# A change to a kernel

A Trainium2 kernel in raw Bass. Each change is traced through the code before it is run; then its result is given, and at the end why.

## The inputs

From the reference program:

~~~python
D_MODEL = 1024
BATCH = 1
SEQ = 1024
DEPTH = 2
GRID_W = 64
EPS = 1e-6
A_HEADS = 8
A_HEAD_DIM = D_MODEL // 16
A_WIDTH = A_HEADS * A_HEAD_DIM
CONV_WIDTH = 3
B_GROUPS = 4
B_GROUP_DIM = D_MODEL // 8
B_WIDTH = B_GROUPS * B_GROUP_DIM
EVEN_IN = 4 * A_WIDTH + 2 * B_WIDTH
EVEN_MIX = A_WIDTH + B_WIDTH
HEAD_DIM = 128
N_HEADS = D_MODEL // HEAD_DIM
N_KV_HEADS = N_HEADS // 4
Q_WIDTH = N_HEADS * HEAD_DIM
KV_WIDTH = N_KV_HEADS * HEAD_DIM
ODD_IN = 2 * Q_WIDTH + 2 * KV_WIDTH
ROPE_THETA = 10000.0
Q_BLOCK = 128
N_EVEN = (DEPTH + 1) // 2
N_ODD = DEPTH // 2
DEPTH_2 = 1
D_MIX = 2 * D_MODEL
D_POOL = D_MIX // 2
D_MLSTM = D_MIX - D_POOL
POOL_WINDOWS = (2, 4, 8, 16)
N_POOL_GROUPS = len(POOL_WINDOWS)
POOL_GROUP_DIM = D_POOL // N_POOL_GROUPS
N_HEADS_2 = 4
HEAD_DIM_2 = D_MLSTM // N_HEADS_2
QKV_BLOCK = 4
N_QKV_BLOCKS = D_MLSTM // QKV_BLOCK
CONV_WIDTH_2 = 5
CHUNK = 128
N_DIRS = 2
NEG_INF = -1e30
_drawn_inputs = setup_inputs
def setup_inputs(seed=0):
    out = dict(first_inputs(seed))
    for name, value in second_inputs(seed + 1).items():
        if name != "x":
            out[name + "_2"] = value
    return out
def setup_inputs(seed=0):
    import zlib
    import numpy as np
    out = dict(_drawn_inputs(seed))
    spreads = {}
    factors = {'norm_odd': 8.0, 'q_gain': 8.0, 'k_gain': 8.0, 'conv_b_2': 4.996}
    for name, (base, spread) in spreads.items():
        noise = np.random.default_rng([zlib.crc32(name.encode()), seed]).standard_normal(out[name].shape)
        drawn = base * np.exp(spread * noise) if base else spread * noise
        out[name] = __import__('jax').numpy.asarray(drawn.astype(out[name].dtype))
    for name, factor in factors.items():
        out[name] = (out[name] * factor).astype(out[name].dtype)
    return out
~~~

## The kernel

This version passes the check below. Parts that the changes do not touch are left out, as marked.

~~~python
from contextlib import ExitStack
import numpy as np
import concourse.bass as bass
from concourse import mybir
P = 128
S = 1024
D = 1024
KT = D // P
HALF = 512
EPS = 1e-6
F32 = mybir.dt.float32
F32R = mybir.dt.float32r
# ... lines 13 to 17 left out
HEADS, KV_HEADS = 8, 2
# ... lines 19 to 22 left out
PAD = 8
MH = 4
MD = 256
VE = MD + 1
CH = S // P
NDIR = 2
# ... lines 29 to 31 left out
BASE = np.cumsum([0, EVEN_IN, EVEN_OUT, ODD_IN, ODD_OUT, SEC_IN, SEC_OUT]).tolist()
# ... lines 33 to 41 left out
def linker(eng, step):
    count = {}
    def link(instruction, semaphore=None):
        semaphore = step if semaphore is None else semaphore
        instruction.then_inc(semaphore, 1)
        count[id(semaphore)] = count.get(id(semaphore), 0) + 1
        eng.wait_ge(semaphore, count[id(semaphore)])
    def signal(semaphore):
        eng.sem_inc(semaphore, 1)
        count[id(semaphore)] = count.get(id(semaphore), 0) + 1
    return link, signal
def build(nc, x_t, weight_units, channel_params, ident_in, dft_d, dft_s, rope, edge, masks, block_mask,
          qkv_blocks, gate_w, gate_b, pool_w, reset_mask, out):
    ctx = ExitStack()
    with ctx:
        def sem(name):
            return ctx.enter_context(nc.semaphore(name))
# ... lines 59 to 81 left out
        ones = keep("ones", [P, P])
# ... lines 83 to 94 left out
        phase_start = at[0]
# ... lines 96 to 114 left out
        q_hi = keep("q_hi", [P, 2, S], F32R)
        q_lo = keep("q_lo", [P, 2, S], F32R)
# ... lines 117 to 124 left out
        sz_q = keep("sz_q", [P, 2, S])
        q_raw = keep("q_raw", [P, 2, S])
        sq_b = keep("sq_b", [P, S])
        rstd_b = keep("rstd_b", [P, S])
# ... lines 129 to 148 left out
        pw_sb = keep("pw_sb", [P, 2, 2, MD])
# ... lines 150 to 159 left out
        k_tok = keep("k_tok", [P, 2, CH, MD])
        bm_b = keep("bm_b", [P, NDIR, S])
        state = keep("state", [P, NDIR, 2, VE])
        num_a = keep("num_a", [P, NDIR, VE])
        assert at[0] <= phase_start
        h_tok = [nc.alloc_sbuf_tensor_at(f"h_tok{h}", [P, CH, MD], F32, offset=phase_start + 8 * h * (S + 4))
                 for h in range(MH)]
        at[0] = phase_start + 4 * KT * (2 * S + 4)
        bd = keep("bd", [P, 3, KT, P])
        blocks_e = keep("blocks_e", [P, 3, KT, 4])
        bmask_e = keep("bmask_e", [P, 32])
        mask_sb = keep("mask_sb", [P, NDIR, P])
        g_tok = keep("g_tok", [P, CH, 32])
        decay_b = keep("decay_b", [P, 2 * MH, CH])
        small = keep("small", [P, NDIR, 4])
# ... lines 175 to 195 left out
        out_e = keep("out_e", [P, 2, S])
        mz_sb = keep("mz_sb", [P, 2, S])
        at[0] = op_start
        o_hi = keep("o_hi", [P, 2 * KT, S], F32R)
        assert at[0] == phase_start
        xf = keep("xf", [P, KT, S])
        o_lo = keep("o_lo", [P, 2 * KT, S], F32R)
# ... lines 203 to 205 left out
        pair = [ctx.enter_context(nc.psum_tensor(f"pair{i}", [P, S], F32)) for i in range(2)]
        aux = ctx.enter_context(nc.psum_tensor("aux", [P, 4 * HALF], F32))
# ... lines 208 to 214 left out
        pair_free = [sem(f"pair_free{i}") for i in range(2)]
# ... lines 216 to 222 left out
        y_made = sem("y_made")
# ... lines 224 to 228 left out
        qsq, qstat, qrstd, qr_ready = sem("qsq"), sem("qstat"), sem("qrstd"), sem("qr_ready")
        raw_ready = sem("raw_ready")
        qhi_ready, q_ready = sem("qhi_ready"), sem("q_ready")
        bg_done, bg_free = sem("bg_done"), sem("bg_free")
# ... lines 233 to 249 left out
        bm_loaded, bm_ready = sem("bm_loaded"), sem("bm_ready")
        prep_done, prep_act, ones_made = sem("prep_done"), sem("prep_act"), sem("ones_made")
# ... lines 252 to 257 stand in the diff
        JOBS = BASE[5] + KT
        def job_of(unit):
# ... lines 260 to 264 left out
        OP0 = {"even": 0, "y1": KT, "odd": 2 * KT, "y2": 3 * KT, "in": 4 * KT, "y3": 5 * KT}
        UNIT0 = {"even": BASE[0], "y1": BASE[1], "odd": BASE[2], "y2": BASE[3], "in": BASE[4], "y3": BASE[5]}
        Y0 = {"y1": 0, "y2": KT, "y3": 2 * KT}
        Y_DRAM = {"y1": y1_dram, "y2": y2_dram, "y3": y3_dram}
        THROUGH = {"y1": KT - 2, "y2": KT - 1, "y3": 2 * KT - 2}
        STORED = {"y1": (0, 0), "y2": (3, 3), "y3": (7, 6)}
        def stored(layer, n):
            return 16 * (STORED[layer][n % 2] + n // 2 + 1)
        def back(layer, k):
# ... lines 274 to 279 stand in the diff
        @block.sync
        def _(sp):
# ... lines 282 to 288 left out
            def store_y(layer, n, buf):
                if n < THROUGH[layer]:
                    sp.wait_ge(y_made, Y0[layer] + n + 1)
                    sp.dma_start(Y_DRAM[layer][n], buf[:, n % 2, :]).then_inc(y_stored[n % 2], 16)
            def load_y(layer, k, buf, slots):
                sp.wait_ge(y_stored[k % 2], stored(layer, k))
                if k >= slots:
                    sp.wait_ge(op_ready, OP0[layer] + k - slots + 1)
# ... lines 297 to 306 left out
            for j in range(AB):
# ... lines 308 to 310 left out
                if j == 2:
                    sp.wait_ge(op_ready, KT)
                    for k in range(THROUGH["y1"]):
# ... lines 314 to 318 left out
            sp.wait_ge(op_ready, OP0["odd"] + KT)
            sp.wait_ge(x_stored, 16 * KT)
            sp.dma_start(rope_sb[:, :, :], rope).then_inc(rope_in, 16)
            for h in range(HEADS):
# ... lines 323 to 329 stand in the diff
                    for k in range(KT):
                        sp.dma_start(xc[:, k, :], x1_dram[k]).then_inc(x_loaded[k], 16)
            weights_to(BASE[3] + 4)
            sp.wait_ge(op_ready, OP0["y2"] + KT)
# ... lines 334 to 355 left out
            sp.wait_ge(y_made, Y0["y3"] + KT)
# ... lines 357 to 388 left out
            def load_bm(h):
                if h >= 1:
                    sp.wait_ge(wt_made, NDIR * h)
# ... lines 392 to 394 left out
            def load_mz(h):
                for t in range(2):
                    if h >= 1:
                        sp.wait_ge(y_made, Y0["y3"] + KT + 2 * h + t - 1)
# ... lines 399 to 405 left out
            for h in range(MH):
                if h + 1 < MH:
                    load_bm(h + 1)
                else:
                    sp.wait_ge(prep_done, 8 * MH)
                    sp.wait_ge(y_made, Y0["y3"] + KT + 2 * (MH - 2))
# ... lines 412 to 424 left out
            for k in range(KT):
                sp.wait_ge(op_ready, OP0["y3"] + max(q for q in range(THROUGH["y3"]) if q % KT == k) + 1)
                sp.dma_start(xf[:, k, :], x2_dram[k]).then_inc(x_loaded[k], 16)
            sp.wait_ge(op_ready, OP0["y3"] + 2 * KT)
# ... lines 429 to 431 left out
            for k in range(KT):
                sp.wait_ge(out_made, k + 1)
                sp.dma_start(out[k], xf[:, k, :]).then_inc(out_stored[k % 2], 16)
# ... lines 435 to 437 left out
        def _(pool):
# ... lines 439 to 450 left out
            for h in range(MH):
                pool.wait_ge(bm_loaded, 32 * (h + 1))
                for d in range(NDIR):
                    rows = bm_b[:, d, :].rearrange("p (c s) -> p c s", c=CH)
                    pool.tensor_tensor(rows, rows, mask_sb[:, d, :].unsqueeze(1).broadcast_to([P, CH, P]),
                                       ALU.add).then_inc(bm_ready, 1)
# ... lines 457 to 459 left out
        def _(pe):
            def unit(u, job, hi, lo, layer, kt0=0, wait_operand=False, first=True, last=True):
                pe.wait_ge(w_split, u + 1)
                if first and job >= 2:
                    pe.wait_ge(pair_free[job % 2], job // 2)
                acc = pair[job % 2]
                for k in range(KT):
                    if wait_operand:
                        pe.wait_ge(op_ready, OP0[layer] + kt0 + k + 1)
# ... lines 469 to 485 left out
            def fft_channels(j):
# ... lines 487 to 491 left out
                else:
                    pe.wait_ge(y_made, 2 * j - 1)
# ... lines 494 to 521 left out
            def v_transpose(g):
# ... lines 523 to 525 left out
                for t in range(QT):
                    mm = pe.transpose(aux[:, 2 * HALF + t * P:2 * HALF + (t + 1) * P],
                                      prob[:, g, t * P:(t + 1) * P], ident[:, :])
                mm.then_inc(vtr_done, 1)
            for g in range(KV_HEADS):
# ... lines 531 to 535 left out
                else:
                    pe.wait_ge(qrstd, g)
                for half in range(2):
                    cols = slice(half * HALF, (half + 1) * HALF)
# ... lines 540 to 554 stand in the diff
                    for n, (w, x) in enumerate(((wh, op_hi), (wh, op_lo), (wl, op_hi))):
                        mm = pe.matmul(bank, w, x[:, k, cols], start=(k == 0 and n == 0),
                                       stop=(k == KT - 1 and n == 2))
                if part == 1:
# ... lines 559 to 571 stand in the diff
                b = (t % 2) * S
                g = h // GROUP
                rows = slice(i * P, (i + 1) * P)
                for n, (a, k) in enumerate(((q_hi, k_hi), (q_hi, k_lo), (q_lo, k_hi))):
                    for half in range(2):
                        cols = slice(half * HALF, (half + 1) * HALF)
                        mm = pe.matmul(aux[:, b + half * HALF:b + (half + 1) * HALF],
                                       a[:, h % 2, rows], k[:, g, cols],
                                       start=(n == 0), stop=(n == 2))
                mm.then_inc(s_done, 1)
            def turn(t):
                pe.wait_ge(p_ready, t + 1)
# ... lines 584 to 590 stand in the diff
                mm.then_inc(t_done, 1)
            def weigh_values(m):
                pe.wait_ge(pt_ready, 2 * m + 2)
# ... lines 594 to 596 left out
                for k in range(QT):
                    for n, (v, p) in enumerate(((v_hi, pt_hi), (v_hi, pt_lo), (v_lo, pt_hi))):
# ... lines 599 to 624 stand in the diff
            pe.wait_ge(yq_done, 4 * HEADS)
            for e in range(KT):
                unit(BASE[3] + e, BASE[3] + e, op_hi, op_lo, "y2", wait_operand=(e == 0))
                if e == 1:
                    pe.wait_ge(bdt_ready, 3 * KT)
                    for i in range(3 * KT):
                        t, which = i // 3, i % 3
                        pos = (t if which < 2 else KT + t) * 16
                        mm = pe.matmul(aux[:, pos:pos + 16], bdt[:, i, :], gw_sb[:, which * KT + t, :],
                                       start=(which != 1), stop=(which != 0))
# ... lines 635 to 656 left out
            for g in range(4):
                for i in range(4):
# ... lines 659 to 661 left out
                    if i >= 2:
# ... lines 663 to 665 left out
                        if 2 * g + m >= 1:
                            pe.wait_ge(y_made, Y0["y3"] + 2 * g + m)
# ... lines 668 to 681 left out
            pe.wait_ge(pair_free[(BASE[5] - 1) % 2], (BASE[5] - 1) // 2 + 1)
            pe.wait_ge(pair_free[(BASE[5] - 2) % 2], (BASE[5] - 2) // 2 + 1)
            def prepare(h, n):
                if h == 0 and n >= 2:
                    pe.wait_ge(prep_act, n - 1)
                if h >= 1 and n >= 1:
                    pe.wait_ge(prep_act, 8 * h + n)
# ... lines 689 to 695 stand in the diff
                        cols = slice(half * HALF, (half + 1) * HALF)
                        mm = pe.matmul(o[:, cols], bd[:, n // 2, 2 * h + n % 2, :],
                                       c_rows[:, 2 * h + n % 2, cols], start=True, stop=True)
                else:
                    for c in range(4):
                        chunk = 4 * (n % 2) + c
                        for i in range(2):
# ... lines 703 to 706 left out
                            mm = pe.matmul(o[:, c * MD + i * P:c * MD + (i + 1) * P], x,
# ... lines 708 to 725 left out
            for h in range(MH):
                for m in range(NDIR * CH):
# ... lines 728 to 731 left out
                    if m == 0:
                        pe.wait_ge(wt_made, NDIR * (h + 1))
                    if g >= 2:
                        pe.wait_ge(h_done, g - 1)
                    mm = pe.matmul(pair[0][:, d * HALF:d * HALF + VE], kw_t[:, h % 2, d, c * P:(c + 1) * P],
                                   v_tok[:, h % 2, c, :], start=True, stop=True)
                    if n >= 1:
                        pe.wait_ge(state_ready, NDIR * ((CH - 1) * h + n - 1) + d + 1)
# ... lines 740 to 744 left out
                    if n < CH - 1:
# ... lines 746 to 748 left out
                        for i in range(2):
                            o = aux[:, 2 * HALF + i * HALF:2 * HALF + i * HALF + VE]
                            mm = pe.matmul(o, k_w[:, d, i * P:(i + 1) * P], v_tok[:, h % 2, c, :],
                                           start=True, stop=True)
                        mm.then_inc(upd_done, 1)
# ... lines 754 to 756 left out
                        head_scores(h + 1)
                    if h >= 1 and m in TURN_AT:
# ... lines 759 to 771 stand in the diff
                         wait_operand=(e == 0), first=(i == 0), last=(i == 1))
            norm_stats(3, acc_f, aux[:, 0:S])
        @block.scalar
        def _(act):
            link, signal = linker(act, act_step)
            def norm_squares(n, x, sq, acc, x0=None):
                for k in range(KT):
                    if x0 is None:
# ... lines 780 to 794 left out
            def y_hi(layer, k, src, hi):
# ... lines 796 to 798 left out
                else:
                    act.wait_ge(y_made, Y0[layer] + k + 1)
# ... lines 801 to 805 left out
            for j in range(AB):
# ... lines 807 to 821 left out
                link(act.activation(spec[:, :, :].rearrange("p a b -> p (a b)"), aux[:, :],
                                     ACT.Copy), spec_ready)
                wait_job(act, u + 3)
                if j >= 1:
                    act.wait_ge(y_made, 2 * j - 1)
                link(act.activation(sz_b[:, :], pair[(u + 3) % 2][:, :], ACT.Silu), szb_ready)
                signal(pair_free[(u + 3) % 2])
# ... lines 829 to 831 left out
                link(act.activation(y_a[:, 1, :], pair[(u + 5) % 2][:, :], ACT.Silu), sza_ready)
                signal(pair_free[(u + 5) % 2])
            for k in range(KT):
                y_hi("y1", k, stage_y[:, k, :] if k < THROUGH["y1"] else y_a[:, k % 2, :], op_hi)
            act.wait_ge(op_ready, OP0["y1"] + KT)
            norm_squares(1, xa, sq_a, acc_a, 0)
            norm_rstd(2, aux[:, 0:S], rstd_a)
            act.wait_ge(unit_done, BASE[2])
# ... lines 840 to 860 stand in the diff
            whole = slice(0, S)
            for g in range(KV_HEADS):
                u = BASE[2] + 2 * g
                wait_job(act, u)
                raw(g, pair[u % 2][:, :], whole)
                signal(pair_free[u % 2])
                u = BASE[2] + 2 * g + 1
# ... lines 868 to 879 stand in the diff
                u = BASE[2] + 4 + 2 * h
                if c == 0:
# ... lines 882 to 897 stand in the diff
                    act.wait_ge(bg_done, 2 * h + 2)
                    if h >= 2:
# ... lines 900 to 906 stand in the diff
            def gate_silu(h):
                link(act.activation(sz_q[:, h % 2, :], sz_q[:, h % 2, :], ACT.Silu), szq_ready)
            def exponentials(t):
# ... lines 910 to 912 left out
                link(act.activation(prob[:, t % 2, :], aux[:, (t % 2) * S:(t % 2 + 1) * S], ACT.Exp,
                                     bias=stat_b[:, t % 2, 0:1], scale=SCORE_SCALE,
                                     accum_out=stat_b[:, t % 2, 1:2]), exp_done)
            def turned(t):
# ... lines 917 to 919 left out
                link(act.activation(pt_hi[:, :, (t % 2) * P:(t % 2 + 1) * P],
                                     pair[0][:, :].rearrange("p (k q) -> p k q", k=QT),
# ... lines 922 to 929 stand in the diff
            z_half(0, 1)
            for t in range(QT * HEADS):
# ... lines 932 to 943 stand in the diff
                    z_half(h + 1, i // 2 - 2)
                if i == 0:
                    gate_silu(h)
                if not beside and i >= 1:
                    y_hi("y2", i - 1, q_raw[:, (i - 1) % 2, :], op_hi)
# ... lines 949 to 955 left out
            act.wait_ge(op_ready, OP0["in"] + KT)
# ... lines 957 to 969 left out
            for g in range(4):
# ... lines 971 to 983 left out
                for i in range(2):
# ... lines 985 to 987 left out
                    if n >= 1:
                        act.wait_ge(y_made, Y0["y3"] + n)
# ... lines 990 to 1012 left out
            for t in range(KT):
                u = BASE[4] + 24 + t
                wait_job(act, u)
                if t < 2:
                    act.wait_ge(y_stored[t], stored("y3", KT - 2 + t))
# ... lines 1018 to 1025 left out
            def take(h, n):
                act.wait_ge(prep_done, 8 * h + n + 1)
                if h >= 2 and n == 0:
                    act.wait_ge(ab_done, NDIR * CH * (h - 1))
                    act.wait_ge(upd_done, NDIR * (CH - 1) * (h - 1))
                    act.wait_ge(kw_ready, NDIR * (CH - 1) * (h - 1))
                src = aux[:, S:2 * S] if h == 0 and n % 2 else aux[:, 0:S]
# ... lines 1033 to 1038 left out
                else:
                    act.wait_ge(ones_made, 1)
                    dst = v_tok[:, b, chunks, 0:MD]
                    src = src.rearrange("p (c d) -> p c d", c=4)
                link(act.activation(dst, src, ACT.Copy), prep_act)
            def decayed(h, q):
# ... lines 1045 to 1047 left out
                if c == 0:
                    act.wait_ge(bm_ready, NDIR * h + d + 1)
# ... lines 1050 to 1061 left out
            for q in range(NDIR * CH):
                decayed(0, q)
            for h in range(MH):
                for m in range(NDIR * CH):
                    d = m % 2
                    g = NDIR * CH * h + m
                    act.wait_ge(ab_done, g + 1)
                    if g >= 2:
                        act.wait_ge(h_done, g - 1)
                    link(act.activation(num_a[:, d, :], pair[0][:, d * HALF:d * HALF + VE],
                                         ACT.Copy), acp_ready)
                    if h + 1 < MH and PREP_AT <= m < PREP_AT + 8:
                        take(h + 1, m - PREP_AT)
                    if h >= 1 and m == 0:
                        head_factor(h - 1)
                    if h + 1 < MH and 2 <= m < 10:
# ... lines 1078 to 1084 stand in the diff
            norm_rstd(5, aux[:, 0:S], rstd_f)
        @block.vector
        def _(dve):
            link, signal = linker(dve, dve_step)
            def low_part(lo, full, hi, done):
                link(dve.tensor_tensor(lo, full, hi, ALU.subtract), done)
            def norm_apply(n, x, stage, rstd, gain, hn0, op0):
                dve.wait_ge(rstd_ready, n + 1)
                for k in range(KT + 1):
                    if k < KT:
                        link(dve.scalar_tensor_tensor(out=stage[:, k % 2, :], in0=x[:, k, :], scalar=gain(k),
                                               in1=rstd[:, :], op0=ALU.mult, op1=ALU.mult), hn_ready)
                    if k >= 1:
                        low(k - 1, stage[:, (k - 1) % 2, :], op0)
            def low(k, full, op0, hi=None, lo=None):
                dve.wait_ge(hi_ready, op0 + k + 1)
                low_part((op_lo if lo is None else lo)[:, k, :], full,
                         (op_hi if hi is None else hi)[:, k, :], op_ready)
# ... lines 1103 to 1174 left out
            def add_residual(unit0, k, x):
                job = unit0 + k
                wait_job(dve, job)
                link(dve.tensor_tensor(x[:, k, :], pair[job % 2][:, :], x[:, k, :], ALU.add), x_done)
                signal(pair_free[job % 2])
# ... lines 1180 to 1184 left out
            norm_apply(1, xa, stage_a, rstd_a, lambda k: col("norm_odd", k), KT, OP0["odd"])
            dve.wait_ge(x_stored, 16 * KT)
            dve.wait_ge(op_ready, OP0["odd"] + KT)
            dve.wait_ge(rope_in, 16)
            def rotate(r, gain, cols):
                dve.wait_ge(raw_ready, r + 1)
                for n in range(2):
                    link(dve.scalar_tensor_tensor(out=q_raw[:, n, cols], in0=q_raw[:, n, cols],
# ... lines 1193 to 1216 stand in the diff
                    dve.wait_ge(exp_done, t - 1)
                link(dve.reduce_max(stat_b[:, t % 2, 2:3], aux[:, (t % 2) * S:(t % 2 + 1) * S], AX.X))
                link(dve.tensor_scalar(stat_b[:, t % 2, 0:1], stat_b[:, t % 2, 2:3], -SCORE_SCALE, None,
                                ALU.mult), neg_ready)
            def normalise(t):
                dve.wait_ge(exp_done, t + 1)
                link(dve.reciprocal(stat_b[:, t % 2, 3:4], stat_b[:, t % 2, 1:2]))
                link(dve.tensor_scalar(prob[:, t % 2, :], prob[:, t % 2, :], stat_b[:, t % 2, 3:4], None,
                                ALU.mult), p_ready)
            def turned_low(t):
                dve.wait_ge(pt_hi_ready, t + 1)
                cols = slice((t % 2) * P, (t % 2 + 1) * P)
                low_part(pt_lo[:, :, cols], pair[0][:, :].rearrange("p (k q) -> p k q", k=QT),
                         pt_hi[:, :, cols], pt_ready)
            def gate_values(n):
# ... lines 1232 to 1237 left out
                cols = slice(m * 2 * P, (m + 1) * 2 * P)
                link(dve.tensor_tensor(y_b[:, h % 2, cols], pair[1][:, HALF:HALF + 2 * P],
                                sz_q[:, h % 2, cols], ALU.mult), yq_done)
                if m == 3:
# ... lines 1242 to 1248 stand in the diff
            for t in range(QT * HEADS):
                h, i = t // QT, t % QT
                beside = h + 1 < HEADS
                if t + 1 < QT * HEADS:
                    normalise(t + 1)
                turned_low(t)
                if t + 2 < QT * HEADS:
                    maxima(t + 2)
                if t >= 2 and t % 2 == 0:
# ... lines 1258 to 1265 stand in the diff
            low(KT - 1, y_b[:, (KT - 1) % 2, :], OP0["y2"])
            dve.wait_ge(consts_d, 80)
            def block_diagonal(dst, blocks, mask, done=None):
                link(dve.tensor_tensor(dst.rearrange("p (m o) -> p m o", o=4),
                                       blocks.unsqueeze(1).broadcast_to([P, 32, 4]),
                                       mask[:, :].unsqueeze(2).broadcast_to([P, 32, 4]), ALU.mult), done)
# ... lines 1272 to 1286 left out
            dve.wait_ge(op_ready, OP0["in"] + KT)
# ... lines 1288 to 1306 left out
            for g, w in enumerate(WINDOWS):
                left = (w - 1) // 2
                right = w - 1 - left
                for i in range(2):
                    n = 2 * g + i
                    dve.wait_ge(px_ready, n + 1)
                    src, length, span, b = pool_pad[:, :], S + 2 * PAD, 1, 0
                    while span < w:
# ... lines 1315 to 1317 left out
                        src, b, span = conv_acc[:, b, :], 1 - b, 2 * span
# ... lines 1319 to 1328 left out
                for i in range(2):
# ... lines 1330 to 1332 left out
                    if n >= 2:
                        dve.wait_ge(y_stored[n % 2], stored("y3", n - 2))
# ... lines 1335 to 1384 left out
            def weigh_scores(h, d):
                dve.wait_ge(st_done, h + 1)
                dve.wait_ge(e_ready, NDIR * CH * h + CH * (d + 1))
                link(dve.tensor_tensor(kw_t[:, h % 2, d, :], aux[:, 0:S], bm_b[:, d, :], ALU.mult), wt_made)
            def weigh_keys(h, m):
# ... lines 1390 to 1396 left out
                if ks >= 2:
                    dve.wait_ge(upd_done, ks - 1)
# ... lines 1399 to 1401 left out
            def finish(h, m):
# ... lines 1403 to 1407 left out
                if n < CH - 1:
                    dve.wait_ge(upd_done, ks + 1)
# ... lines 1410 to 1416 left out
                dve.wait_ge(acp_ready, g + 1)
                num = num_a[:, d, :]
                if n >= 1:
                    dve.wait_ge(ab_done, g + 1)
                    link(dve.scalar_tensor_tensor(out=num, in0=pair[1][:, d * HALF:d * HALF + VE],
                                                scalar=g_tok[:, c, 8 + r:9 + r], in1=num,
                                                op0=ALU.mult, op1=ALU.add))
                link(dve.tensor_scalar(small[:, d, 2:3], num[:, MD:VE], -1.0, g_tok[:, c, 24 + r:25 + r],
                                     ALU.mult, ALU.max))
                link(dve.tensor_tensor(small[:, d, 0:1], small[:, d, 2:3], num[:, MD:VE], ALU.max))
                link(dve.reciprocal(small[:, d, 1:2], small[:, d, 0:1]))
                if n < CH // 2:
                    link(dve.tensor_scalar(h_tok[h][:, c, :], num[:, 0:MD], small[:, d, 1:2], None,
                                    ALU.mult), h_done)
                else:
                    link(dve.scalar_tensor_tensor(out=h_tok[h][:, c, :], in0=num[:, 0:MD],
                                           scalar=small[:, d, 1:2], in1=h_tok[h][:, c, :],
                                           op0=ALU.mult, op1=ALU.add), h_done)
                    link(dve.bn_stats(bn6[:, c, :], h_tok[h][:, c, :]))
            def norm_step(h, c):
                if c == 0:
                    dve.wait_ge(rh_ready, h + 1)
                link(dve.tensor_scalar(h_tok[h][:, c, :], h_tok[h][:, c, :], bn2[:, c, 0:1],
# ... lines 1440 to 1453 stand in the diff
                weigh_scores(0, d)
            for h in range(MH):
                weigh_keys(h, 0)
                for m in range(NDIR * CH):
                    if m + 1 < NDIR * CH:
                        weigh_keys(h, m + 1)
                    finish(h, m)
                    if h + 1 < MH and 0 <= m - WEIGHTS_AT < NDIR:
# ... lines 1462 to 1478 stand in the diff
                link(dve.scalar_tensor_tensor(out=xf[:, k, :], in0=xf[:, k, :], scalar=col("final_norm", k),
                                       in1=rstd_f[:, :], op0=ALU.mult, op1=ALU.mult))
            for k in range(KT):
                add_residual(BASE[5], k, xf)
# ... lines 1483 to 1486 left out
            for k in range(KT):
                link(dve.scalar_tensor_tensor(out=xf[:, k, :], in0=xf[:, k, :], scalar=col("norm_out", k),
                                       in1=rstd_f[:, :], op0=ALU.mult, op1=ALU.mult), out_made)
def _tables():
# ... lines 1491 to 1493 left out
    scale = 1.0 / np.sqrt(S * P)
# ... lines 1495 to 1522 left out
def _units(w, blocks):
    out = []
    for b in blocks:
        cols, k0 = b if isinstance(b, tuple) else (b, 0)
        part = w[k0 * P:(k0 + KT) * P][:, cols]
# ... lines 1528 to 1583 left out
~~~

## The check

Each version is built for the chip and then run in the instruction-level simulator with its race detector on. The run must end, and the outputs must be finite and agree with the reference within bounds. A version can fail by a data race, a semaphore race, a deadlock, NaN or inf, wrong values, a read of memory that it has not written, or a refusal by the build. The simulator fills memory that was never written with NaN and refuses most reads of bytes that still belong to an earlier tile.

## Change 1, to the kernel above

~~~diff
--- before.py
+++ after.py
@@ -252,6 +252,7 @@
         st_done, e_ready, wt_made, ab_done = sem("st_done"), sem("e_ready"), sem("wt_made"), sem("ab_done")
         kw_ready, upd_done, state_ready, acp_ready, h_done = (
             sem("kw_ready"), sem("upd_done"), sem("state_ready"), sem("acp_ready"), sem("h_done"))
+        ht_read = sem("ht_read")
         bn_ready, rh_ready, ln_done, ht_done = sem("bn_ready"), sem("rh_ready"), sem("ln_done"), sem("ht_done")
         mz_in = [sem(f"mz_in{i}") for i in range(2)]
         out_made, out_stored = sem("out_made"), [sem(f"out_stored{i}") for i in range(2)]
@@ -274,6 +275,11 @@
             before = {"y1": 0, "y2": int(k < THROUGH["y1"]),
                       "y3": int(k % KT < THROUGH["y1"]) + int(k % KT < THROUGH["y2"])}[layer]
             return 16 * (before + k // KT + 1)
+        def side_bank(h, n):
+            if h >= 1:
+                return pair[1][:, 0:HALF]
+            return (pair[1][:, 0:HALF], pair[1][:, HALF:S], aux[:, 0:HALF], aux[:, HALF:S],
+                    pair[0][:, 0:HALF], pair[0][:, HALF:S])[n]
         PREP_AT, SCORES_AT, WEIGHTS_AT, LN_AT, TURN_AT = 1, 9, 10, 2, (12, 14)
         ROWS_AT = 3
         block = ctx.enter_context(nc.Block())
@@ -323,7 +329,7 @@
                 weights_to(min(BASE[2] + 11 + 2 * h, BASE[3] + 3))
                 store_y("y2", h, y_b)
                 if h == HEADS - 2:
-                    sp.wait_ge(q_ready, KV_HEADS + 2 * HEADS)
+                    sp.wait_ge(q_ready, KV_HEADS + HEADS)
                     for k in range(THROUGH["y2"]):
                         load_y("y2", k, q_raw, 2)
                     sp.wait_ge(s_done, QT * HEADS)
@@ -540,15 +546,14 @@
                     mm = pe.matmul(aux[:, cols], ones[:, :], sq_b[:, cols], start=True, stop=True)
                 mm.then_inc(qstat, 1)
                 v_transpose(g)
-            bank = pair[1][:, 0:HALF]
             def piece(h, which, c, part):
                 u = BASE[2] + 4 + 2 * h + which
                 cols = slice(c * HALF, (c + 1) * HALF)
+                bank = side_bank(h, 4 * which + c)
                 if part == 0:
                     pe.wait_ge(w_split, u + 1)
-                    n = 6 * h + (2 * c if which == 0 else 4 + c)
-                    if n >= 1:
-                        pe.wait_ge(bg_free, n)
+                    if h >= 1:
+                        pe.wait_ge(bg_free, 6 * h + 4 * which + c)
                 for k in range(4 * part, 4 * part + 4):
                     wh = w_hi[:, u % 2, k * P:(k + 1) * P]
                     wl = w_lo[:, u % 2, k * P:(k + 1) * P]
@@ -559,13 +564,16 @@
                     mm.then_inc(bg_done if c == 0 else unit_done, 1)
             def q_stats(h, c):
                 pe.wait_ge(qsq, KV_HEADS + 2 * h + c + 1)
-                pe.wait_ge(bg_free, 6 * h + 2 * c + 1)
-                pe.matmul(bank, ones[:, :], sq_b[:, c * HALF:(c + 1) * HALF],
+                if h >= 1:
+                    pe.wait_ge(bg_free, 6 * h + 2 + c)
+                else:
+                    pe.wait_ge(qrstd, KV_HEADS)
+                pe.matmul(side_bank(h, 2 + c), ones[:, :], sq_b[:, c * HALF:(c + 1) * HALF],
                           start=True, stop=True).then_inc(qstat, 1)
             def scores(t):
                 h, i = t // QT, t % QT
                 if i == 0:
-                    pe.wait_ge(q_ready, KV_HEADS + 2 * h + 2)
+                    pe.wait_ge(q_ready, KV_HEADS + h + 1)
                     pe.wait_ge(v_ready, KV_HEADS)
                 if t >= 2:
                     pe.wait_ge(exp_done, t - 1)
@@ -584,7 +592,7 @@
                 if t >= 1:
                     pe.wait_ge(pt_ready, t)
                 else:
-                    pe.wait_ge(pair_free[0], (BASE[2] + 4) // 2)
+                    pe.wait_ge(bg_free, 6)
                 for k in range(QT):
                     mm = pe.transpose(pair[0][:, k * P:(k + 1) * P],
                                       prob[:, t % 2, k * P:(k + 1) * P], ident[:, :])
@@ -599,26 +607,33 @@
                         mm = pe.matmul(pair[1][:, HALF:HALF + 2 * P], v[:, g, k, :], p[:, k, :],
                                        start=(k == 0 and n == 0), stop=(k == QT - 1 and n == 2))
                 mm.then_inc(pv_done, 1)
+            pe.wait_ge(pair_free[0], (BASE[2] + 4) // 2)
             pe.wait_ge(pair_free[1], (BASE[2] + 4) // 2)
             for c in range(2):
                 piece(0, 0, c, 0)
                 piece(0, 0, c, 1)
-                q_stats(0, c)
             piece(0, 1, 0, 0)
+            q_stats(0, 0)
+            q_stats(0, 1)
             piece(0, 1, 0, 1)
             scores(0)
             scores(1)
             piece(0, 1, 1, 0)
             piece(0, 1, 1, 1)
+            BESIDE = {0: [(0, 0, 0)], 1: [(0, 0, 1)], 2: [(0, 1, 0)], 3: [(0, 1, 1)],
+                      5: [(1, 0, 0), (1, 0, 1)], 6: [(1, 1, 0)], 7: [(1, 1, 1)]}
             for t in range(QT * HEADS):
                 h, i = t // QT, t % QT
                 turn(t)
-                if h + 1 < HEADS and i in (2, 4):
-                    q_stats(h + 1, i // 2 - 1)
+                if h + 1 < HEADS and i == 4:
+                    q_stats(h + 1, 0)
                 if t + 2 < QT * HEADS:
                     scores(t + 2)
                 if h + 1 < HEADS:
-                    piece(h + 1, i // 4, i // 2 % 2, i % 2)
+                    if i == 4:
+                        q_stats(h + 1, 1)
+                    for which, c, part in BESIDE.get(i, []):
+                        piece(h + 1, which, c, part)
                 if i % 2:
                     weigh_values(t // 2)
             pe.wait_ge(pt_ready, QT * HEADS)
@@ -689,7 +704,7 @@
                 if h >= 1 and n == 0:
                     pe.wait_ge(wt_made, NDIR * h)
                     if h >= 3:
-                        pe.wait_ge(y_made, Y0["y3"] + KT + 2 * (h - 2))
+                        pe.wait_ge(ht_read, 2 * (h - 2))
                 o = aux[:, S:2 * S] if h == 0 and n % 2 else aux[:, 0:S]
                 if n < 4:
                     for half in range(2):
@@ -759,13 +774,14 @@
                         if m == TURN_AT[0]:
                             pe.wait_ge(wt_made, NDIR * min(h + 2, MH))
                         else:
-                            pe.wait_ge(y_made, Y0["y3"] + KT + 2 * (h - 1) + 1)
+                            pe.wait_ge(ht_read, 2 * h - 1)
                         turn_head(h - 1, TURN_AT.index(m), aux[:, 0:S])
-            pe.wait_ge(y_made, Y0["y3"] + KT + 2 * (MH - 1))
+            pe.wait_ge(ht_read, 2 * (MH - 1))
             pe.wait_ge(state_ready, NDIR * (CH - 1) * MH)
             for i in range(2):
                 turn_head(MH - 1, i, aux[:, i * S:(i + 1) * S])
-            pe.wait_ge(y_made, Y0["y3"] + 2 * KT)
+            pe.wait_ge(acp_ready, NDIR * CH * MH)
+            pe.wait_ge(h_done, NDIR * CH * MH)
             for e in range(KT):
                 for i in range(2):
                     unit(BASE[5] + 2 * e + i, BASE[5] + e, o_hi, o_lo, "y3", kt0=KT * i,
@@ -840,21 +856,19 @@
             split_norm(KT, stage_a, op_hi)
             act.wait_ge(op_ready, OP0["odd"] + KT)
             act.wait_ge(x_stored, 16 * KT)
-            def raw(r, src, cols):
-                if r >= 1:
-                    act.wait_ge(q_ready, min(r, max(KV_HEADS, r - 1)))
+            def raw(n, src, cols):
+                if n >= 1:
+                    act.wait_ge(q_ready, n)
                 half = P // 2
                 link(act.activation(sq_b[:, cols], src, ACT.Square), qsq)
                 link(act.activation(q_raw[:, 0, cols], src, ACT.Copy))
                 link(act.activation(q_raw[0:half, 1, cols], src[half:P], ACT.Copy))
                 link(act.activation(q_raw[half:P, 1, cols], src[0:half], ACT.Copy))
                 signal(raw_ready)
-            def head_rstd(r, src, cols, freed=None):
-                act.wait_ge(qstat, r + 1)
+            def head_rstd():
+                link(act.activation(rstd_b[:, :], rstd_b[:, :], ACT.Exp, scale=-0.5), qrstd)
+            def head_ln(src, cols):
                 link(act.activation(rstd_b[:, cols], src, ACT.Ln, bias=eps_col[:, :], scale=1.0 / P))
-                if freed is not None:
-                    signal(freed)
-                link(act.activation(rstd_b[:, cols], rstd_b[:, cols], ACT.Exp, scale=-0.5), qrstd)
             def split_hi(r, dst, cols):
                 act.wait_ge(qr_ready, r + 1)
                 link(act.activation(dst, q_raw[:, 0, cols], ACT.Copy), qhi_ready)
@@ -868,12 +882,13 @@
                 wait_job(act, u)
                 link(act.activation(prob[:, g, :], pair[u % 2][:, :], ACT.Copy), vt_ready)
                 signal(pair_free[u % 2])
-                head_rstd(g, aux[:, 0:S], whole)
+                act.wait_ge(qstat, g + 1)
+                head_ln(aux[:, 0:S], whole)
+                head_rstd()
                 split_hi(g, k_hi[:, g, :], whole)
                 act.wait_ge(vtr_done, g + 1)
                 link(act.activation(v_hi[:, g, :, :].rearrange("p a b -> p (a b)"),
                                      aux[:, 2 * HALF:4 * HALF], ACT.Copy), vhi_ready)
-            bank = pair[1][:, 0:HALF]
             def columns(c):
                 return slice(c * HALF, (c + 1) * HALF)
             def q_raw_half(h, c):
@@ -882,16 +897,25 @@
                     act.wait_ge(bg_done, 2 * h + 1)
                 else:
                     act.wait_ge(unit_done, u + 1)
-                raw(KV_HEADS + 2 * h + c, bank, columns(c))
+                raw(KV_HEADS + h, side_bank(h, c), columns(c))
                 signal(bg_free)
                 if c == 1:
                     signal(pair_free[u % 2])
-            def q_rstd_half(h, c):
-                head_rstd(KV_HEADS + 2 * h + c, bank, columns(c), bg_free)
-            def q_hi_half(h, c):
+            def q_sums(h, c):
+                act.wait_ge(qstat, KV_HEADS + 2 * h + c + 1)
+                bank = side_bank(h, 2 + c)
+                if c == 0:
+                    link(act.activation(rstd_b[:, columns(0)], bank, ACT.Copy))
+                    signal(bg_free)
+                else:
+                    head_ln(bank, columns(1))
+                    signal(bg_free)
+                    head_ln(rstd_b[:, columns(0)], columns(0))
+                    head_rstd()
+            def q_hi_head(h):
                 if h >= 2:
                     act.wait_ge(s_done, QT * (h - 1))
-                split_hi(KV_HEADS + 2 * h + c, q_hi[:, h % 2, columns(c)], columns(c))
+                split_hi(KV_HEADS + h, q_hi[:, h % 2, :], whole)
             def z_half(h, c):
                 u = BASE[2] + 5 + 2 * h
                 if c == 0:
@@ -900,7 +924,7 @@
                         act.wait_ge(yq_done, 4 * (h - 1))
                 else:
                     act.wait_ge(unit_done, u + 1)
-                link(act.activation(sz_q[:, h % 2, columns(c)], bank, ACT.Copy))
+                link(act.activation(sz_q[:, h % 2, columns(c)], side_bank(h, 4 + c), ACT.Copy))
                 signal(bg_free)
                 if c == 1:
                     signal(pair_free[u % 2])
@@ -922,8 +946,9 @@
                                      ACT.Copy), pt_hi_ready)
             for c in range(2):
                 q_raw_half(0, c)
-                q_rstd_half(0, c)
-                q_hi_half(0, c)
+            for c in range(2):
+                q_sums(0, c)
+            q_hi_head(0)
             z_half(0, 0)
             exponentials(0)
             exponentials(1)
@@ -932,12 +957,14 @@
                 h, i = t // QT, t % QT
                 beside = h + 1 < HEADS
                 turned(t)
-                if beside and i in (2, 4):
-                    q_rstd_half(h + 1, i // 2 - 1)
+                if beside and i == 4:
+                    q_sums(h + 1, 0)
                 if t + 2 < QT * HEADS:
                     exponentials(t + 2)
-                if beside and i in (3, 5):
-                    q_hi_half(h + 1, i // 2 - 1)
+                if beside and i == 4:
+                    q_sums(h + 1, 1)
+                if beside and i == 5:
+                    q_hi_head(h + 1)
                 if beside and i in (1, 3):
                     q_raw_half(h + 1, i // 2)
                 if beside and i in (5, 7):
@@ -1078,7 +1105,8 @@
                         decayed(h + 1, 2 * (m - 2))
                         decayed(h + 1, 2 * (m - 2) + 1)
             head_factor(MH - 1)
-            act.wait_ge(y_made, Y0["y3"] + 2 * KT)
+            act.wait_ge(h_done, NDIR * CH * MH)
+            act.wait_ge(upd_done, NDIR * (CH - 1) * MH)
             for k in range(2 * KT):
                 y_hi("y3", k, xf[:, k % KT, :] if k < THROUGH["y3"] else out_e[:, k % 2, :], o_hi)
             norm_squares(3, xf, sq_f, acc_f, 2 * KT)
@@ -1193,24 +1221,24 @@
                                                   scalar=col(gain, n), in1=rope_sb[:, n, cols],
                                                   op0=ALU.mult, op1=ALU.mult))
                 link(dve.tensor_tensor(q_raw[:, 0, cols], q_raw[:, 0, cols], q_raw[:, 1, cols], ALU.add))
-                dve.wait_ge(qrstd, r + 1)
-                link(dve.tensor_tensor(q_raw[:, 0, cols], q_raw[:, 0, cols], rstd_b[:, cols], ALU.mult),
-                     qr_ready)
+            def scale_head(n):
+                dve.wait_ge(qrstd, n + 1)
+                link(dve.tensor_tensor(q_raw[:, 0, :], q_raw[:, 0, :], rstd_b[:, :], ALU.mult), qr_ready)
             def split_lo(r, lo, hi, cols):
                 dve.wait_ge(qhi_ready, r + 1)
                 low_part(lo, q_raw[:, 0, cols], hi, q_ready)
             whole = slice(0, S)
             for g in range(KV_HEADS):
                 rotate(g, "k_gain", whole)
+                scale_head(g)
                 split_lo(g, k_lo[:, g, :], k_hi[:, g, :], whole)
                 dve.wait_ge(vhi_ready, g + 1)
                 low_part(v_lo[:, g, :, :].rearrange("p a b -> p (a b)"), aux[:, 2 * HALF:4 * HALF],
                          v_hi[:, g, :, :].rearrange("p a b -> p (a b)"), v_ready)
             def q_rotate_half(h, c):
                 rotate(KV_HEADS + 2 * h + c, "q_gain", slice(c * HALF, (c + 1) * HALF))
-            def q_lo_half(h, c):
-                cols = slice(c * HALF, (c + 1) * HALF)
-                split_lo(KV_HEADS + 2 * h + c, q_lo[:, h % 2, cols], q_hi[:, h % 2, cols], cols)
+            def q_lo_head(h):
+                split_lo(KV_HEADS + h, q_lo[:, h % 2, :], q_hi[:, h % 2, :], whole)
             def maxima(t):
                 dve.wait_ge(s_done, t + 1)
                 if t >= 2:
@@ -1242,7 +1270,8 @@
                     signal(y_made)
             for c in range(2):
                 q_rotate_half(0, c)
-                q_lo_half(0, c)
+            scale_head(KV_HEADS)
+            q_lo_head(0)
             maxima(0)
             maxima(1)
             normalise(0)
@@ -1258,8 +1287,9 @@
                     gate_values(t // 2 - 1)
                 if beside and i in (2, 4):
                     q_rotate_half(h + 1, i // 2 - 1)
-                if beside and i in (3, 5):
-                    q_lo_half(h + 1, i // 2 - 1)
+                if beside and i == 5:
+                    scale_head(KV_HEADS + h + 1)
+                    q_lo_head(h + 1)
                 if not beside and i >= 1:
                     low(i - 1, q_raw[:, (i - 1) % 2, :], OP0["y2"])
             gate_values(4 * HEADS - 1)
@@ -1440,14 +1470,17 @@
                                       rstd_h[:, c:c + 1], ALU.subtract, ALU.mult))
                 if c == CH - 1:
                     signal(ln_done)
-            def head_out(h, i, src):
+            def out_skip(h, i):
                 n = 2 * h + i
                 if h >= 1:
                     dve.wait_ge(y_stored[i], stored("y3", KT + 2 * h - 2 + i))
                 link(dve.tensor_scalar(out_e[:, i, :], c_rows[:, n, :], col("skip", n), None, ALU.mult))
+            def out_gain(h, i, src):
+                n = 2 * h + i
                 dve.wait_ge(ht_done, n + 1)
                 link(dve.scalar_tensor_tensor(out=out_e[:, i, :], in0=src, scalar=col("mh_norm", n),
-                                            in1=out_e[:, i, :], op0=ALU.mult, op1=ALU.add))
+                                            in1=out_e[:, i, :], op0=ALU.mult, op1=ALU.add), ht_read)
+            def out_gate(h, i):
                 dve.wait_ge(mz_in[i], 16 * (h + 1))
                 link(dve.tensor_tensor(out_e[:, i, :], out_e[:, i, :], mz_sb[:, i, :], ALU.mult), y_made)
             for d in range(NDIR):
@@ -1462,17 +1495,34 @@
                         weigh_scores(h + 1, m - WEIGHTS_AT)
                     if h >= 1 and LN_AT <= m < LN_AT + CH:
                         norm_step(h - 1, m - LN_AT)
-                    if h >= 1 and m - 1 in TURN_AT:
-                        head_out(h - 1, TURN_AT.index(m - 1), aux[:, 0:S])
+                    if h >= 1:
+                        for i in range(2):
+                            if m == TURN_AT[i] - 2:
+                                out_skip(h - 1, i)
+                            if m == TURN_AT[i]:
+                                out_gain(h - 1, i, aux[:, 0:S])
+                            if m == TURN_AT[i] + 1:
+                                out_gate(h - 1, i)
                 for c in range(CH):
                     link(dve.bn_aggr(bn2[:, c, :], bn6[:, c, :]))
                 signal(bn_ready)
+            def y_low(k):
+                low(k, xf[:, k % KT, :] if k < THROUGH["y3"] else out_e[:, k % 2, :], OP0["y3"], o_hi, o_lo)
+            for i in range(2):
+                out_skip(MH - 1, i)
+            y_low(0)
             for c in range(CH):
                 norm_step(MH - 1, c)
+            for k in (1, 2):
+                y_low(k)
             for i in range(2):
-                head_out(MH - 1, i, aux[:, i * S:(i + 1) * S])
-            for k in range(2 * KT):
-                low(k, xf[:, k % KT, :] if k < THROUGH["y3"] else out_e[:, k % 2, :], OP0["y3"], o_hi, o_lo)
+                out_gain(MH - 1, i, aux[:, i * S:(i + 1) * S])
+            for k in range(3, 6):
+                y_low(k)
+            for i in range(2):
+                out_gate(MH - 1, i)
+            for k in range(6, 2 * KT):
+                y_low(k)
             dve.wait_ge(r_loaded, 16)
             for k in range(KT):
                 dve.wait_ge(x_loaded[k], 48)
~~~

### Trace

1. Hunks in order.
- New semaphore `ht_read`.
- New `side_bank`: head 0 gets six banks in `pair[1]`, `aux[0:S]` and `pair[0]`; later heads keep `pair[1][0:HALF]`.
- SP waits `q_ready` at KV_HEADS+HEADS.
- PE `piece`, `q_stats`, `scores`, `turn`: new `bg_free`, `qrstd` and `q_ready` counts; schedule `BESIDE`.
- PE `prepare` and `turn_head` guards use `ht_read`; the y3 units wait on `acp_ready` and `h_done`.
- ACT: `raw`, `head_rstd`, `head_ln`, `q_sums`, `q_hi_head`, `z_half`; rstd and split are per head.
- ACT starts `y_hi("y3")` after `h_done` and `upd_done`.
- DVE: `scale_head`, `q_lo_head` per head.
- DVE: `head_out` becomes `out_skip`, `out_gain`, `out_gate`, and the tail interleaves `y_low` with `norm_step(MH-1, c)`.

2. Are the `bg_free` counts consistent? ACT signals six times a head: raw 0, raw 1, sums 0, sums 1, z 0, z 1. Head 1 on PE: piece(1,0,0) waits 6, piece(1,0,1) waits 7, `q_stats` wait 8 and 9, piece(1,1,0) waits 10, piece(1,1,1) waits 11. Each equals the signals due before that reuse; head 7 starts at 42, likewise.

3. Head 0 skips `bg_free`. Its pieces use both halves of `pair[1]`, then both of `pair[0]`, after the two `pair_free` waits at (BASE[2]+4)//2. `q_stats(0,c)` uses aux banks 0 and 1, whose last reader is `head_ln(aux[:, 0:S])` for g=1; `pe.wait_ge(qrstd, KV_HEADS)` follows it. `scores(0)` overwrites them after `q_ready` 3, which follows both `q_sums`. `turn(0)` waits `bg_free` 6, so `pair[0]` and the upper bank of `pair[1]` have been read. Every accumulation group open in head 0 has its own bank, so no start flag clears another's bits, as the Trainium skill's PSUM page requires.

4. Per-head counts: `raw(KV_HEADS+h)` waits `q_ready` 2+h, meaning head h-1 is split. That protects `q_raw`, `sq_b` and `rstd_b`. `raw_ready` and `qsq` remain two per Q head, matching `rotate(KV_HEADS+2h+c)` and `qsq, KV_HEADS+2h+c+1`. `qrstd`, `qr_ready`, `qhi_ready` and `q_ready` become one per head, ten in all; SP waits for 10. `q_hi_head(h)` waits `s_done` 8(h-1), which covers the scores of head h-2, and `q_lo` follows `qhi_ready`.

5. Can the interleaving deadlock? At i=4 PE does turn, q_stats 0, scores, q_stats 1; ACT does turned, sums 0, exponentials, sums 1. q_stats 1 needs sums 0, which needs only q_stats 0. DVE scales at i=5 after `maxima(t+2)`, ACT splits after `exponentials(t+2)`, and PE's `scores` at i=6 needs `q_ready` KV_HEADS+h+2, produced there. z half 0 at i=5 follows piece(1,0,1) at i=5. No cycle.

6. `ht_read` increments at each `out_gain`. prepare(3) waits 2, so head 0's turned output has been read. For h=1, turn i=1 waits 1, which DVE gives at m=12 after PE's first turn. For h=3 it waits 5. The final turns wait 6. The writes of `out_e` run skip(0) m=10, skip(1) and gain(0) m=12, gate(0) m=13, gain(1) m=14, gate(1) m=15. `y_made` keeps its order.
turn_head(2,0) in loop h=3 waits `wt_made` 8; is the read by out_gain(1,1) ordered? The later `h_done` waits of head 3 follow it in DVE's linked sequence. Closed.

7. The y3 tail reuses memory, so addresses matter. `o_hi` is kept from `op_start`, then `assert at[0] == phase_start`: it ends at phase_start. Then `xf` occupies phase_start+0 to +8·1024·4 = +32768, and `o_lo` is kept next. `keep`'s body is left out; with sizes exact, `o_lo[:, 0, :]` covers +32768 to +36864. That exactness is supported by the reserved `4 * KT * (2 * S + 4)` = 65664, which equals 32896 + 32768 for rows padded to S+4 and plain rows.

8. `h_tok[h]` lies at phase_start + 8·h·1028, each CH·MD·4 = 8192 bytes. h_tok[0] is 0..8192, h_tok[1] 8224..16416, h_tok[2] 16448..24640, h_tok[3] 24672..32864. So h_tok[3] passes the end of `xf` by 96 bytes, into `o_lo[:, 0, 0:24]`. Those bytes are h_tok[3], chunk 7, columns 232 to 255.

9. When is `o_lo[:, 0]` now written? The tail runs `out_skip` twice, `y_low(0)`, then `norm_step(MH - 1, c)` for c=0..7. `y_low(0)` waits only `hi_ready` for tile 0; ACT gives that after `act.wait_ge(h_done, NDIR * CH * MH)` and `upd_done`, neither of which requires the head's normalisation. Its subtract writes the low part into `o_lo[:, 0, :]`, hence over 24 values of h_tok[3] in every partition.

10. Then norm_step(3, 7) reads h_tok[3][:, 7, :] and writes it in place through `tensor_scalar(h_tok[h][:, c, :], ...)`. Its last 24 inputs are low parts of y3 tile 0, so tokens of chunk 7 are wrong in those channels. The write also puts (value - mean)·rstd into `o_lo[:, 0, 0:24]`, later multiplied by the y3 weights as a low part. No later line rewrites `o_lo` tile 0. The old tail ran all `low` calls after both `head_out`, which kept this alias harmless.

11. Would it surface as a race first? `y_low(0)` and norm_step are both DVE, each completed by `link`; PE's turn follows `ln_done`, and PE's operand read comes after that on PE's queue. All are ordered and finite. The bytes are written, so no unwritten read.

12. The rest of the tail: `out_skip` reads the final `c_rows` before `y_low` reaches tiles 6 and 7, and those wait until after the gates. SP's loads into `xf` tiles 4 to 7 are in left-out lines; y_low(3..5) before `out_gate` needs tiles 4 and 5 released by head 2, which cannot be settled here. `ht_read` and `h_done` protect aux and the pairs before the y3 units.

13. Ranking: the attention reschedule closes on its counts. The fault met on every schedule is the 96-byte overlap of h_tok[3] with `o_lo` tile 0, now written before normalisation. It damages both the last head's values and an operand of the last projection with ordinary-sized finite numbers. The forecast is wrong values; the remaining doubt is unseen padding in `keep`.

Verdict before the run: it gives wrong values (chance of passing: 21 in 100).

### Result

The version read memory that it had not written, or went out of bounds.

~~~text
RuntimeError: Attempt to read data for sbuf tensor h_tok3_126 (id: 83) accessed memory that's potentially conflicting with
  - o_lo_154 (line 73, 
~~~

## Trying a fix

Steps 8 to 10 found this: the message's h_tok3_126 is h_tok[3], its o_lo_154 is tile 0, written by y_low(0) over the last 96 bytes. PE's final turn reads them too, so y_low(0) must follow out_gain(MH-1, 1). The message is cut at line 73.

~~~diff
--- before.py
+++ after.py
@@ -1511,12 +1511,9 @@
             for i in range(2):
                 out_skip(MH - 1, i)
-            y_low(0)
             for c in range(CH):
                 norm_step(MH - 1, c)
-            for k in (1, 2):
-                y_low(k)
             for i in range(2):
                 out_gain(MH - 1, i, aux[:, i * S:(i + 1) * S])
-            for k in range(3, 6):
+            for k in range(6):
                 y_low(k)
             for i in range(2):
~~~

Both out_gain calls wait for the last two ht_done counts, so PE has finished with h_tok[3] before o_lo tile 0 is written. Tiles 0 to 2 move together, which keeps the op_ready order. The turns need no op_ready count, so no visible cycle arises. The main doubt is unseen: whether the loads of xf tiles 4 and 5 can complete before out_gate, and what o_hi covers while ACT starts early. Chance of passing: 80 in 100.

The patched version passed the check.

The pass confirms that the new order clears the refusal; the patched version was not run on a chip. The patch cures the fault. It gives up running `y_low(0)` ahead of the last head's normalisation, and tiles 1 and 2 ahead of its `out_gain` calls; tiles 1 and 2 move only to keep the `op_ready` order. The bytes stay shared; whether the `h_tok` offsets could be changed instead rests on left-out lines. The message names the whole tensor `o_lo`; that the shared part is tile 0 comes from the addresses, not from the message. "must follow out_gain(MH-1, 1)" is too strict: PE's final turn is the bound. The try guessed at that turn's left-out reads and at `keep`.

## Why change 1 failed

The deciding rule is in the check's own text: the simulator refuses most reads of bytes that still belong to an earlier tile. Here `y_low(0)` had written the shared bytes through `o_lo`, and the message reports the later read through `h_tok[3]` as conflicting with it. Before the change every `low` of y3 followed both `head_out` calls, and each of these waited on `ht_done`, so `h_tok[3]` was dead by then. A chip would be harmed too: by the code's addresses the normalisation would read low parts as values and write into an operand of the last projection (not run).

The trace in hindsight. Steps 8 to 10 found the overlap and the order. Step 11 went wrong: "The bytes are written, so no unwritten read." It assumed that written bytes are enough. Applied to step 10's read of `h_tok[3][:, 7, :]`, the check's rule gives a refusal at the read, before any output can be compared, so step 13's forecast of wrong values names the wrong kind of failure.

Step 6 holds: before turn_head(2,0) PE has waited on `h_done` counts of head 3, which DVE reaches only after out_gain(1,1). Step 7's inference does not hold: `4 * KT * (2 * S + 4)` is 65664, which is 32768 + 32896, but it proves nothing about whether `keep` pads.

Step 12 left `xf` tiles 4 and 5 open, which was fair because SP's lines are left out. The patched version still runs `y_low(3)` to `y_low(5)` before `out_gate` and passed, so their loads do not wait for those gates.

To carry over. When a change moves a write to one buffer ahead of the last read of another placed by explicit offset, compute both byte ranges, and class a read through the older name as most likely a refused read before counting wrong values.
